# A change to a kernel

A Trainium2 kernel in Tile. Each change is traced through the code before it is run; then its result is given, and at the end why.

## The inputs

From the reference program:

~~~python
D_MODEL = 1024
BATCH = 1
SEQ = 512
DEPTH = 1
HEAD_DIM = 64
FOX_HEADS = 8
MOBA_HEADS = 8
FOX_WIDTH = FOX_HEADS * HEAD_DIM
MOBA_WIDTH = MOBA_HEADS * HEAD_DIM
ROPE_DIM = HEAD_DIM // 4
ROPE_THETA = 500000.0
FOX_Q_BLOCK = 128
FOX_FORGET_BIAS = 2.0
MOBA_BLOCK = 256
MOBA_TOPK = 3
MOBA_Q_CHUNK = 32
RMS_EPS = 1e-6
IN_SPLITS = (FOX_WIDTH, FOX_WIDTH, FOX_WIDTH, FOX_WIDTH,
             MOBA_WIDTH, MOBA_WIDTH, MOBA_WIDTH, MOBA_WIDTH,
             D_MODEL, D_MODEL, FOX_HEADS)
IN_WIDTH = 4 * FOX_WIDTH + 4 * MOBA_WIDTH + 2 * D_MODEL + FOX_HEADS
kernel_name = "fox_moba_gated_hybrid"
_drawn_inputs = setup_inputs
def setup_inputs(seed: int = 0) -> dict:
    key = jax.random.key(seed)
    ks = jax.random.split(key, 12)
    f32 = jnp.float32
    x = jax.random.normal(ks[0], (BATCH, SEQ, D_MODEL), f32)
    norm_g = 1.0 + 0.02 * jax.random.normal(ks[1], (DEPTH, D_MODEL), f32)
    w_in = jax.random.normal(ks[2], (DEPTH, D_MODEL, IN_WIDTH), f32) * D_MODEL ** -0.5
    b_f = FOX_FORGET_BIAS + 0.1 * jax.random.normal(ks[3], (DEPTH, FOX_HEADS), f32)
    b_gate = 0.02 * jax.random.normal(ks[4], (DEPTH, 2, D_MODEL), f32)
    fox_q_g = 1.0 + 0.02 * jax.random.normal(ks[5], (DEPTH, HEAD_DIM), f32)
    fox_k_g = 1.0 + 0.02 * jax.random.normal(ks[6], (DEPTH, HEAD_DIM), f32)
    moba_q_g = 1.0 + 0.02 * jax.random.normal(ks[7], (DEPTH, HEAD_DIM), f32)
    moba_k_g = 1.0 + 0.02 * jax.random.normal(ks[8], (DEPTH, HEAD_DIM), f32)
    w_fox = jax.random.normal(ks[9], (DEPTH, FOX_WIDTH, D_MODEL), f32) * FOX_WIDTH ** -0.5
    w_moba = jax.random.normal(ks[10], (DEPTH, MOBA_WIDTH, D_MODEL), f32) * MOBA_WIDTH ** -0.5
    w_out = jax.random.normal(ks[11], (DEPTH, D_MODEL, D_MODEL), f32) * D_MODEL ** -0.5
    return {"x": x, "norm_g": norm_g, "w_in": w_in, "b_f": b_f, "b_gate": b_gate,
            "fox_q_g": fox_q_g, "fox_k_g": fox_k_g, "moba_q_g": moba_q_g,
            "moba_k_g": moba_k_g, "w_fox": w_fox, "w_moba": w_moba, "w_out": w_out}
def setup_inputs(seed=0):
    import zlib
    import numpy as np
    out = dict(_drawn_inputs(seed))
    spreads = {}
    factors = {'norm_g': 8.0,
     'b_f': 6.431,
     'b_gate': 8.0,
     'fox_q_g': 8.0,
     'fox_k_g': 8.0,
     'moba_q_g': 8.0,
     'moba_k_g': 8.0}
    for name, (base, spread) in spreads.items():
        noise = np.random.default_rng([zlib.crc32(name.encode()), seed]).standard_normal(out[name].shape)
        drawn = base * np.exp(spread * noise) if base else spread * noise
        out[name] = __import__('jax').numpy.asarray(drawn.astype(out[name].dtype))
    for name, factor in factors.items():
        out[name] = (out[name] * factor).astype(out[name].dtype)
    return out
~~~

## The kernel

This version passes the check below. Parts that the changes do not touch are left out, as marked.

~~~python
from contextlib import ExitStack
import concourse.bass as bass
import concourse.tile as tile
from concourse import mybir
from concourse._compat import with_exitstack
F32 = mybir.dt.float32
F32R = mybir.dt.float32r
F16 = mybir.dt.float16
AF = mybir.ActivationFunctionType
OP = mybir.AluOpType
AX = mybir.AxisListType
P = 128
S = 512
D = 1024
NT = S // P
KT = D // P
HD = 64
CW = 256
EPS = 1e-6
PSC = 16384.0
NEG = -3.0e38
WARM = 9
WR = 4
C_NG, C_BG, C_FQ, C_FK, C_MQ, C_MK, C_BF, C_GQ, C_GK, C_END = 0, 8, 24, 25, 26, 27, 28, 36, 52, 68
@with_exitstack
def fox_moba_kernel(ctx: ExitStack, tc, xT, x, w_in, w_fl, w_fox, w_moba, w_out, cst, rope, out):
    nc = tc.nc
    V, A, G, T = nc.vector, nc.scalar, nc.gpsimd, nc.tensor
    con = ctx.enter_context(tc.tile_pool(name="con", bufs=1))
    sb = ctx.enter_context(tc.tile_pool(name="sb", bufs=1))
    dr = ctx.enter_context(tc.tile_pool(name="dr", bufs=1, space=bass.MemoryType.DRAM))
    ps = ctx.enter_context(tc.tile_pool(name="ps", bufs=1, space=bass.MemoryType.PSUM))
    stage = {}
    def enter(name):
        if stage:
            stage.pop("guard").__exit__(None, None, None)
        stage["guard"] = tc.tile_pool(name=name, bufs=1, reuse_waits="tile")
        stage["pool"] = stage["guard"].__enter__()
    def t2(tag, bufs, name, shape=(P, 512), dt=F32):
        pool = stage["pool"] if tag in ("qs", "ys") else sb
        return pool.tile(list(shape), dt, name=name, tag=tag, bufs=bufs)
    def pst(tag, bufs, name):
        return ps.tile([P, 512], F32, name=name, tag=tag, bufs=bufs)
    def pj(name):
        return pst("pj", 2, name)
    def tp(name):
        return pst("tp", 3, name)
    XT, RAW = {}, {}
    def first_loads():
        def xt(eng, k):
            XT[k] = t2("y", 15, f"xt{k}")
            eng.dma_start(out=XT[k], in_=xT[:, k, :])
        def w(k0, k1):
            j = k0 // 2
            if j not in RAW:
                RAW[j] = sb.tile([P, 4, CW], F32, name=f"wr_qk{j}", tag="wr", bufs=WR)
            for c, nm in enumerate(("fqa", "fka")):
                nc.sync.dma_start(out=RAW[j].rearrange("p (k c) w -> p k c w", c=2)[:, k0 - 2 * j:k1 - 2 * j, c, :],
                                  in_=w_in[COLS[nm] // CW, :, k0:k1, :])
        nc.scalar.dma_start(out=cs, in_=cst)
        AFTER = {0: ((0, 1),), 1: ((1, 2), (2, 3)), 2: ((3, 4),), 3: ((4, 6),), 5: ((6, 8),)}
# ... lines 62 to 66 left out
    COLS = {}
# ... lines 68 to 76 left out
    cs = con.tile([P, C_END], F32, name="cs")
    rp = con.tile([P, NT, 32], F32, name="rp")
    wfl = con.tile([P, KT, 8], F32, name="wfl")
    def col(c, n=1):
        return cs[:, c:c + n]
    ident = con.tile([P, P], F32, name="ident")
    mask = con.tile([P, 512], F32, name="mask")
    enter("start")
    first_loads()
    triU = stage["pool"].tile([P, P], F32, name="triU")
    ones = stage["pool"].tile([P, P], F32, name="ones")
# ... lines 88 to 91 left out
    A.activation(wsc, wsc, AF.Square)
    wps = pst("tp", 3, "warm_ps")
    for i in range(WARM):
        T.matmul(wps.rearrange("p (n c) -> p n c", c=P), warm, warm[:, None, :].to_broadcast([P, 4, P]), start=True, stop=True)
    G.memset(ones, 1.0)
    G.affine_select(ident, ones, pattern=[[1, P]], compare_op=OP.is_equal, fill=0.0,
# ... lines 98 to 103 left out
    def last_on(engine):
        return next(i for i in reversed(nc.cur_bb.bb.instructions) if i.engine == engine)
    def behind(engine=mybir.EngineType.DVE):
        return tc.issue_after(last_on(engine))
    Gh = con.tile([P, KT, S], F32R, name="Gh")
    Gl = con.tile([P, KT, S], F32R, name="Gl")
    Z = {}
    def split_x(*ks):
        for k in ks:
            Z[k] = [stage["pool"].tile([P, S], F32R, name=f"Z{hl}{k}") for hl in "hl"]
            for c in (slice(0, 256), slice(256, S)) if k == 0 else (slice(0, S),):
                xt = XT[k][:, c]
                zh, zl = (z[:, c] for z in Z[k])
                A.activation(zh, xt, AF.Copy, scale=col(C_NG + k))
                with behind():
                    V.scalar_tensor_tensor(zl, xt, col(C_NG + k), zh.bitcast(F32), op0=OP.mult, op1=OP.subtract)
    chunks = {}
    def split(src, n, name, half=False):
        hi = sb.tile([P, 4, 264], F32R, name=f"wh_{name}", tag="wh", bufs=4)
        lo = sb.tile([P, 4, 264], F32R, name=f"wl_{name}", tag="wl", bufs=4)
        A.activation(hi[:, :, 0:n], src, AF.Copy)
        for eng, q in ((V, slice(0, 2)), (G, slice(2, 4))) if half else ((V, slice(0, 4)),):
            eng.tensor_tensor(out=lo[:, q, 0:n], in0=src[:, q], in1=hi[:, q, 0:n].bitcast(F32), op=OP.subtract)
        return hi, lo
    def load_fl(name, c0, hf):
        raw = sb.tile([P, 4, CW], F32, name=f"wr_{name}{hf}", tag="qk", bufs=4)
        nc.sync.dma_start(out=raw, in_=w_in[c0 // CW, :, 4 * hf:4 * hf + 4, :])
        hi, lo = split(raw, CW, f"{name}{hf}")
        f = wfl[:, 4 * hf:4 * hf + 4, :]
        A.activation(hi[:, :, CW:264], f, AF.Copy)
        V.tensor_tensor(out=lo[:, :, CW:264], in0=f, in1=hi[:, :, CW:264].bitcast(F32), op=OP.subtract)
        chunks.setdefault(name, []).append((hi, lo))
    def first_split(j, pieces):
        wide = "p (k c) -> p k c"
        raw = RAW[j].rearrange("p a b -> p (a b)").rearrange(wide, c=512)
        hi, lo = (sb.tile([P, 4, 264], F32R, name=f"w{q}_qk{j}", tag=f"w{q}", bufs=4)
                  .rearrange("p a b -> p (a b)")[:, 0:1024].rearrange(wide, c=512) for q in "hl")
        for ks, c, on_v, xs in pieces:
# ... lines 142 to 148 left out
            split_x(*xs)
        chunks.setdefault("qk", []).append((hi, lo))
    def joint():
        banks = [pst(tag, 2 if tag == "pj" else 3, f"qk_{i}") for i, tag in enumerate(("pj", "pj", "lg", "lg"))]
        for kk in range(KT):
            hi, lo = (w[:, kk % 2] for w in chunks["qk"][kk // 2])
            zh, zl = Z[kk]
            for c in (slice(0, CW), slice(CW, 512)) if kk < 2 else (slice(0, 512),):
                for t in range(NT):
                    st = slice(t * P, (t + 1) * P)
                    for i, (z, w) in enumerate(((zh, hi), (zh, lo), (zl, hi))):
                        T.matmul(banks[t][:, c], z[:, st], w[:, c], start=(kk == 0 and c.start == 0 and i == 0),
                                 stop=(kk == KT - 1 and i == 2), skip_group_check=True)
        return banks
    HALF = [False]
    loads, preps, first_prep = [], [], {}
    done = {"loads": 0, "preps": 0}
    def pump(i):
        while True:
            j = done["loads"]
            if j < len(loads) and (j < WR or loads[j - WR][1] < done["preps"] - loads[j][2]):
                loads[j][0]()
                done["loads"] += 1
            elif done["preps"] < len(preps) and done["preps"] <= i + 3:
                preps[done["preps"]]()
                done["preps"] += 1
            else:
                return
    def stream(name):
# ... lines 178 to 187 left out
        for hf in range(cnt):
            raw = {}
            def load(hf=hf, raw=raw):
                raw[0] = sb.tile([P, 4, CW], F32, name=f"wr_{name}{hf}", tag="wr", bufs=WR)
                (nc.gpsimd if soft else nc.sync).dma_start(out=raw[0], in_=w[n, :, 4 * hf:4 * hf + 4, :])
            def prep(hf=hf, raw=raw):
                chunks.setdefault(name, []).append(split(raw[0], CW, f"{name}{hf}", HALF[0] and name[1] in "qkvz"))
            loads.append((load, len(preps), int(soft)))
            preps.append(prep)
    ms2 = con.tile([P, NT, 2], F32, name="ms2")
    mm = con.tile([P, NT], F32, name="mm")
    r = con.tile([P, NT], F32, name="r")
    e2 = con.tile([P, NT], F32, name="e2")
    mh = con.tile([P, 8], F32, name="mh")
    def x_stats():
        G.memset(mh, -0.5)
        for t in range(NT):
            for hf in range(2):
                xt = t2("u", 4, f"x{t}{hf}") if t == NT - 1 else t2("y", 15, f"x{t}{hf}")
                nc.sync.dma_start(out=xt, in_=x[t * P:(t + 1) * P, hf * 512:(hf + 1) * 512])
                A.activation(xt, xt, AF.Square, accum_out=ms2[:, t, hf:hf + 1])
        V.tensor_add(mm, ms2[:, :, 0], ms2[:, :, 1])
        V.tensor_scalar(mm, mm, 1.0 / D, EPS, op0=OP.mult, op1=OP.add)
        V.tensor_scalar(e2, mm, EPS, None, op0=OP.mult)
        G.tensor_tensor(out=r, in0=mm, in1=mh[:, :NT], op=OP.pow)
    rbc = stage["pool"].tile([P, S], F32, name="rbc")
    def norm_row():
        p = pst("lg", 3, "p_rbc")
        for t in range(NT):
            T.transpose(p[:, t * P:(t + 1) * P], r[:, t:t + 1].to_broadcast([P, P]), ident)
        A.activation(rbc, p, AF.Copy)
    def normalise(*ks):
        for k in ks:
            V.scalar_tensor_tensor(XT[k], XT[k], col(C_NG + k), rbc, op0=OP.mult, op1=OP.mult)
            A.activation(Gh[:, k, :], XT[k], AF.Copy)
            V.tensor_tensor(out=Gl[:, k, :], in0=XT[k], in1=Gh[:, k, :].bitcast(F32), op=OP.subtract)
    HT = S // 2
    S_dram = [dr.tile([P, 4, 2, HT], F32, name=f"s_dram{i}") for i in range(2)]
    S_AT = {"S3": (0, 0), "S2": (0, 1), "S1": (1, 0), "S4": (1, 1)}
    SB = []
    def make_sums(k):
        a, b = XT[k], XT[k + 4]
        f0, f1 = (t2("y", 15, "sum_f") for _ in range(2))
        s3, s2, s1, s4 = f0[:, 0:HT], f0[:, HT:S], f1[:, 0:HT], f1[:, HT:S]
        for o, x, y, op in ((s3, a[:, 0:HT], a[:, HT:S], OP.subtract), (s1, a[:, HT:S], b[:, HT:S], OP.add),
                            (s2, s1, a[:, 0:HT], OP.subtract), (s4, b[:, 0:HT], s2, OP.subtract)):
            V.tensor_tensor(out=o, in0=x, in1=y, op=op)
        def store():
            for d, f in zip(S_dram, (f0, f1)):
                G.dma_start(out=d[:, k], in_=f.rearrange("p (s t) -> p s t", t=HT))
        return store
    def load_sums():
        for i in range(2):
            lo, hi = (stage["pool"].tile([P, 4, 2, HT], F32R, name=f"S{i}{hl}") for hl in "lh")
            SB.append([hi, lo])
            nc.gpsimd.dma_start(out=SB[i][1].bitcast(F32), in_=S_dram[i])
    def split_sum(what):
        i, j = S_AT[what]
        hi, lo = (x[:, :, j] for x in SB[i])
        A.activation(hi, lo.bitcast(F32), AF.Copy)
        V.tensor_tensor(out=lo, in0=lo.bitcast(F32), in1=hi.bitcast(F32), op=OP.subtract)
    def left(what, k):
        if what[0] == "S":
            i, j = S_AT[what]
            return [x[:, k, j] for x in SB[i]]
        t, kk = int(what[1]) - 1, 4 * (int(what[2]) - 1) + k
        return [x[:, kk, t * HT:(t + 1) * HT] for x in (Gh, Gl)]
    QN, VT = {}, {}
    xf = con.tile([P, NT, 8], F32, name="xf")
    def mm3(o, pairs, lo_first=False):
        n = len(pairs)
        for i, (a, b) in enumerate(pairs):
            T.matmul(o, a, b, start=(i == 0), stop=(i == n - 1))
    def unit_mm(p, name, t, hfs=(0, 1), first=True, last=True):
        n = CW
        for hf in hfs:
            hi, lo = chunks[name][hf]
            for k in range(4):
                kk = 4 * hf + k
                st = slice(t * P, (t + 1) * P)
                T.matmul(p[:, :n], Gh[:, kk, st], hi[:, k, :n], start=(kk == 0), stop=False)
                T.matmul(p[:, :n], Gh[:, kk, st], lo[:, k, :n], start=False, stop=False)
                T.matmul(p[:, :n], Gl[:, kk, st], hi[:, k, :n], start=False, stop=(kk == KT - 1))
    def evac_qk(p, name, t):
        if name not in QN:
            QN[name] = sb.tile([P, NT, CW], F32, name=f"qn_{name}", tag="qk", bufs=4)
        A.activation(QN[name][:, t, :], p[:, :CW], AF.Copy)
        if t % 2:
            norm_qk(name, slice(t - 1, t + 1))
            if name[0] == "m":
                do_rope(name, slice(t - 1, t + 1))
    def norm_qk(name, ts):
        qn = QN[name][:, ts, :]
        sq = t2("u", 4, "sq", (P, 2, CW))
        ss = sb.tile([P, 2, 4], F32, name="ss", tag="ss", bufs=4)
        ff = sb.tile([P, 2, 4], F32, name="ff", tag="ff", bufs=4)
        A.activation(sq, qn, AF.Square)
        V.tensor_reduce(out=ss, in_=sq.rearrange("p t (h d) -> p t h d", d=HD), axis=AX.X, op=OP.add)
        if name in ("fqa", "fka"):
            V.scalar_tensor_tensor(ss, ss, 1.0 / HD, e2[:, ts, None].to_broadcast([P, 2, 4]), op0=OP.mult, op1=OP.add)
        else:
            V.tensor_scalar(ss, ss, 1.0 / HD, EPS, op0=OP.mult, op1=OP.add)
        f2 = ff.rearrange("p t h -> p (t h)")
        G.tensor_tensor(out=f2, in0=ss.rearrange("p t h -> p (t h)"), in1=mh, op=OP.pow)
        q3 = qn.rearrange("p t (h d) -> p (t h) d", d=HD)
        G.tensor_tensor(out=q3, in0=q3, in1=f2[:, :, None].to_broadcast([P, 8, HD]), op=OP.mult)
    ones4 = con.tile([4, P], F32, name="ones4")
    V.memset(ones4, 1.0)
    VS, SV = {}, {}
    def evac_v(p, name, t):
        if not t:
            both = sb.tile([P, 2, NT * CW], F32, name=f"v_{name}", tag="v", bufs=2)
            VS[name] = both[:, 0, :].rearrange("p (t c) -> p t c", c=CW)
            VT[name] = both[:, 1, :].bitcast(F16).rearrange("p (t h d) -> p t h d", h=4, d=P)
        v = VS[name][:, t, :]
        if name == "fva":
            rt = r[:, t:t + 1]
            A.activation(v, p[:, :CW], AF.Copy, scale=rt)
            V.scalar_tensor_tensor(xf[:, t, :], p[:, CW:264], rt, col(C_BF, 8), op0=OP.mult, op1=OP.add)
            return
        A.activation(v, p[:, :CW], AF.Copy)
        if t == NT - 1:
            split_v(name)
    def split_v(name):
        mx, m4, dg = (sb.tile([n, c], F32, name=f"{nm}_{name}", tag=nm, bufs=2)
                      for nm, n, c in (("vmx", P, 4), ("vm4", 4, 2), ("vdg", 4, 4)))
        sv = SV[name] = sb.tile([P, 4], F32, name=f"sv_{name}", tag="sv", bufs=2)
        vs = VS[name].rearrange("p t (h d) -> p h t d", d=HD)
        V.tensor_reduce(out=mx, in_=vs, axis=AX.XY, op=OP.max, apply_absolute_value=True)
        p = tp("p_mx")
        T.transpose(p[:4, :P], mx, ident)
        V.tensor_reduce(out=m4[:, 0:1], in_=p[:4, :P], axis=AX.X, op=OP.max)
        V.tensor_scalar(m4[:, 1:2], m4[:, 0:1], 1.0e-30, 1.0 / PSC, op0=OP.max, op1=OP.mult)
        V.reciprocal(m4[:, 0:1], m4[:, 1:2])
        V.tensor_scalar(dg, ident[:4, :4], m4[:, 0:1], None, op0=OP.mult)
        T.matmul(p[:, P:P + 4], ones4, dg, start=True, stop=True)
        V.tensor_copy(sv, p[:, P:P + 4])
        for h in range(4):
            hi, lo = (VT[name][:, :, h, q * HD:(q + 1) * HD] for q in range(2))
            A.activation(hi, vs[:, h], AF.Copy, scale=sv[:, h:h + 1])
            V.scalar_tensor_tensor(lo, vs[:, h], sv[:, h:h + 1], hi, op0=OP.mult, op1=OP.subtract)
    CA = {}
    def rope_tables():
        nc.sync.dma_start(out=rp, in_=rope)
        for nm, c in (("mq", C_GQ), ("mk", C_GK)):
            tab = con.tile([P, NT, 32], F32, name=f"tab_{nm}")
            g = col(c, 16)
            G.tensor_tensor(out=tab[:, :, 0:16], in0=rp[:, :, 0:16],
                            in1=g[:, None, :].to_broadcast([P, NT, 16]), op=OP.mult)
            G.tensor_tensor(out=tab[:, :, 16:24], in0=rp[:, :, 16:24],
                            in1=g[:, None, 8:16].to_broadcast([P, NT, 8]), op=OP.mult)
            G.tensor_tensor(out=tab[:, :, 24:32], in0=rp[:, :, 24:32],
                            in1=g[:, None, 0:8].to_broadcast([P, NT, 8]), op=OP.mult)
            CA[nm] = tab
    def do_rope(name, ts):
        qn = QN[name][:, ts, :].rearrange("p t (h d) -> p t h d", d=HD)
        tab = CA[name[:2]]
        ra = stage["pool"].tile([P, 2, 4, 16], F32, name="ra", tag="ra", bufs=2)
        rb = stage["pool"].tile([P, 2, 4, 16], F32, name="rb", tag="rb", bufs=1)
        G.tensor_tensor(out=ra, in0=qn[:, :, :, 0:16],
                        in1=tab[:, ts, None, 0:16].to_broadcast([P, 2, 4, 16]), op=OP.mult)
        G.tensor_tensor(out=rb[:, :, :, 0:8], in0=qn[:, :, :, 8:16],
                        in1=tab[:, ts, None, 16:24].to_broadcast([P, 2, 4, 8]), op=OP.mult)
        G.tensor_tensor(out=rb[:, :, :, 8:16], in0=qn[:, :, :, 0:8],
                        in1=tab[:, ts, None, 24:32].to_broadcast([P, 2, 4, 8]), op=OP.mult)
        G.tensor_tensor(out=qn[:, :, :, 0:16], in0=ra, in1=rb, op=OP.add)
    def first_v(name, tags, at, then):
# ... lines 355 to 368 left out
    def unit(name, t):
        def go():
            p = pj(f"pj_{name}{t}")
            unit_mm(p, name, t)
            if name[1] == "v":
                evac_v(p, name, t)
            else:
                evac_qk(p, name, t)
        return go
    def tr_mm(p, name, c):
        cc = slice(c * P, (c + 1) * P)
        for hf in range(2):
            hi, lo = chunks[name][hf]
            for k in range(4):
                kk = 4 * hf + k
                gh, gl = Z[kk] if name[0] == "f" else (Gh[:, kk, :], Gl[:, kk, :])
                T.matmul(p, hi[:, k, cc], gh, start=(kk == 0), stop=False)
                T.matmul(p, hi[:, k, cc], gl, start=False, stop=False)
                T.matmul(p, lo[:, k, cc], gh, start=False, stop=(kk == KT - 1))
    ZS = {}
    def unit_z(name, c):
        def go():
            p = (tp if name == "fzb" else pj)(f"pz_{name}{c}")
            tr_mm(p, name, c)
            z = t2("y", 15, f"zs_{name}{c}")
            s = t2("y", 15, "sg") if name == "mzb" else t2("u", 4, "sg")
            if name[0] == "f":
                V.tensor_tensor(out=z, in0=p, in1=rbc, op=OP.mult)
                A.activation(s, z, AF.Tanh, scale=0.5)
                V.scalar_tensor_tensor(z, s, 1.0, z, op0=OP.add, op1=OP.mult)
            else:
                A.activation(s, p, AF.Tanh, scale=0.5)
                V.scalar_tensor_tensor(z, s, 1.0, p, op0=OP.add, op1=OP.mult)
            ZS[name[0], 2 * (name[2] == "b") + c] = z
        return go
    LR = con.tile([64, S], F32R, name="LR")
    KLt, Q2t = {}, {}
    def zero_kl():
        for o in range(2):
            Q2t[o] = stage["pool"].tile([P, S], F32R, name=f"Q2{o}")
        for b in range(2):
            for o in range(2):
                KLt.setdefault(o, []).append(stage["pool"].tile([P, S], F32R, name=f"KL{o}{b}"))
        for o in range(2):
            rows = slice(HD, P) if o == 0 else slice(0, HD)
            for tl in KLt[o] + [Q2t[o]]:
                G.memset(tl[rows, :].bitcast(F32), 0.0)
    FG = []
    def forget_exp():
        f2 = xf.rearrange("p t h -> p (t h)")
        FG.extend(stage["pool"].tile([P, NT * 8], F32, name=f"fg_{i}") for i in range(7))
        na, e = FG[:2]
        V.tensor_scalar(na, f2, -1.0, None, op0=OP.mult)
        V.tensor_tensor(out=na, in0=na, in1=f2, op=OP.min)
        A.activation(e, na, AF.Exp)
    def forget():
# ... lines 425 to 427 left out
        pre = stage["pool"].tile([P, NT, 8], F32, name="fg_pre")
        V.tensor_scalar(d, e, 2.0, None, op0=OP.add)
        V.reciprocal(d, d)
        V.tensor_tensor(out=s, in0=e, in1=d, op=OP.mult)
        V.tensor_tensor(out=s2, in0=s, in1=s, op=OP.mult)
        V.tensor_scalar(acc, s2, 1.0 / 17, None, op0=OP.mult)
        for k in (15, 13, 11, 9, 7, 5, 3):
            V.scalar_tensor_tensor(acc, acc, 1.0 / k, s2, op0=OP.add, op1=OP.mult)
        V.scalar_tensor_tensor(acc, acc, 1.0, s, op0=OP.add, op1=OP.mult)
        V.tensor_scalar(lf, f2, 0.0, None, op0=OP.min)
        V.scalar_tensor_tensor(lf, acc, -2.0, lf, op0=OP.mult, op1=OP.add)
        l3 = lf.rearrange("p (t h) -> p t h", h=8)
        V.memset(pre[:, 0, :], 0.0)
        for t in range(1, NT):
            V.tensor_tensor(out=pre[:, t, :], in0=pre[:, t - 1, :], in1=l3[:, t - 1, :], op=OP.add)
        return lambda: forget_sums(lf, pre)
    def forget_sums(lf, pre):
        n = NT * 8
        pc = tp("p_c")
        T.matmul(pc[:, :n], triU, lf, start=True, stop=False)
        T.matmul(pc[:, :n], ones, pre.rearrange("p t h -> p (t h)"), start=False, stop=True)
        c8 = stage["pool"].tile([P, NT, 8], F32, name="c8")
        ch = stage["pool"].tile([P, NT, 8], F32R, name="ch")
        cl = stage["pool"].tile([P, NT, 8], F32R, name="cl")
        V.tensor_scalar(c8, pc[:, :n].rearrange("p (t h) -> p t h", h=8), 8.0, None, op0=OP.mult)
        V.tensor_copy(ch, c8)
        V.tensor_tensor(out=cl, in0=c8, in1=ch.bitcast(F32), op=OP.subtract)
# ... lines 455 to 458 left out
        V.tensor_copy(c4[:, :, 24:32], cl.bitcast(F32))
        V.tensor_scalar(c4[:, :, 32:40], ch.bitcast(F32), -1.0, None, op0=OP.mult)
        V.tensor_scalar(c4[:, :, 40:48], cl.bitcast(F32), -1.0, None, op0=OP.mult)
        return lambda: forget_rows(c4)
    def forget_rows(c4):
        pl = tp("p_LR")
        for t in range(NT):
            T.transpose(pl[:64, t * P:(t + 1) * P], c4[:, t, :], ident)
        A.activation(LR, pl[:64, :], AF.Copy)
    def moba_begin():
        for o in range(2):
            rows = slice(HD, HD + 32) if o == 0 else slice(0, 32)
            for tl in KLt[o]:
                G.memset(tl[rows, :].bitcast(F32), 0.0)
    Y = {}
    mkn = con.tile([P, 16, 4], F32, name="negm")
    rs = con.tile([P, 16, 4], F32, name="rsum")
    ri = con.tile([P, 16, 4], F32, name="rinv")
    R_dram = dr.tile([16, NT, P], F32, name="r_dram")
    def attn_group(br, half, gq, gk):
# ... lines 479 to 483 left out
        st = {}
        def Tr(pr):
            def go():
                pq, pk = tp("p_qT"), tp("p_kT")
                for t in range(NT):
                    T.transpose(pq[:, t * P:(t + 1) * P], qn[:, t, pr * P:(pr + 1) * P], ident)
                for t in range(NT):
                    T.transpose(pk[:, t * P:(t + 1) * P], kn[:, t, pr * P:(pr + 1) * P], ident)
                for o in range(2):
                    h = 2 * pr + o
                    me, ot = (slice(0, HD), slice(HD, P)) if o == 0 else (slice(HD, P), slice(0, HD))
                    qs = t2("qs", 4, "QS", dt=F32R)
                    kh = t2("qs", 4, "KH", dt=F32R)
                    kl = KLt[o][pr]
                    A.activation(qs[me, :], pq[me, :], AF.Copy, scale=gq[me, :])
                    V.scalar_tensor_tensor(qs[ot, :], pq[me, :], gq[me, :], qs[me, :].bitcast(F32),
                                           op0=OP.mult, op1=OP.subtract)
                    A.activation(kh[me, :], pk[me, :], AF.Copy, scale=gk[me, :])
                    if direct:
                        A.activation(kh[ot, :], pk[me, :], AF.Copy, scale=gk[me, :])
                    else:
                        nc.scalar.dma_start(out=kh[ot, :].bitcast(F32), in_=kh[me, :].bitcast(F32))
                    V.scalar_tensor_tensor(kl[me, :], pk[me, :], gk[me, :], kh[me, :].bitcast(F32),
                                           op0=OP.mult, op1=OP.subtract)
                    q2 = qs
                    if fox:
                        q2 = Q2t[o]
                        lr = slice(HD, HD + 4) if o == 0 else slice(0, 4)
                        hh = hb + h
                        nc.sync.dma_start(out=q2[lr, :].bitcast(F32), in_=LR[hh:32:8, :].bitcast(F32))
                        nc.sync.dma_start(out=kl[lr, :].bitcast(F32), in_=LR[32 + hh:64:8, :].bitcast(F32))
                        if direct:
                            V.tensor_copy(q2[me, :], qs[me, :].bitcast(F32))
                        else:
                            nc.scalar.dma_start(out=q2[me, :].bitcast(F32), in_=qs[me, :].bitcast(F32))
                    st[h] = (qs, kh, kl, q2)
            return go
        def Aa(h):
            def go():
                qs, kh, kl, q2 = st[h]
                hh = hb + h
                ths = {}
                for both in ((0, 2), (1,), (3,)):
                    n = P * sum(i + 1 for i in both)
                    pt = pst("lg", 3, "lg")
                    c = 0
                    for i in both:
                        m = P * (i + 1)
                        lg = pt[:, c:c + m]
                        qt = slice(i * P, (i + 1) * P)
                        T.matmul(lg, qs[:, qt], kh[:, :m], start=True, stop=False)
                        T.matmul(lg, q2[:, qt], kl[:, :m], start=False, stop=True)
                        V.tensor_tensor_reduce(lg, lg, mask[:, 512 - m:512], -0.125, 3.0e38,
                                               op0=OP.add, op1=OP.min, accum_out=mkn[:, hh, i:i + 1])
                        A.activation(lg, lg, AF.Exp, bias=mkn[:, hh, i:i + 1], scale=-1.0,
                                     accum_out=rs[:, hh, i:i + 1])
                        c += m
                    ph = stage["pool"].tile([P, 2, n], F16, name=f"h{both[0]}", tag=f"h{both[0]}", bufs=1)
                    th = stage["pool"].tile([P, 2, n // P, P], F16, name=f"t{both[0]}", tag=f"t{both[0]}", bufs=3)
                    A.activation(ph[:, 0, :], pt[:, :n], AF.Copy, scale=PSC)
                    V.scalar_tensor_tensor(ph[:, 1, :], pt[:, :n], PSC, ph[:, 0, :], op0=OP.mult, op1=OP.subtract)
                    nc.sync.dma_start_transpose(out=th.rearrange("p q j t -> p (q j) t"), in_=ph.rearrange("p q n -> p (q n)"))
                    for i in both:
                        ths[i] = th[:, :, (1 if i == 2 else 0):, :]
                st[h] = ths
                if h % 2:
                    inverse_sums(h // 2)
                if h == 3:
                    sums_in(0)
            return go
        def inverse_sums(pr):
            h0 = hb + 2 * pr
            sums = rs[:, h0:h0 + 2, :]
            V.tensor_tensor(out=sums, in0=sums, in1=SV[f"{br}v{half}"][:, 2 * pr:2 * pr + 2, None].to_broadcast([P, 2, NT]),
                            op=OP.mult)
            V.reciprocal(ri[:, h0:h0 + 2, :], sums)
        def sums_out(pr):
            h0 = hb + 2 * pr
            p = tp("p_ri")
            T.transpose(p[:8, :P], ri[:, h0:h0 + 2, :].rearrange("p h t -> p (h t)"), ident)
            rt = sb.tile([8, P], F32, name="rinv_t", tag="rinv_t", bufs=1)
            A.activation(rt, p[:8, :P], AF.Copy, scale=0.5 / PSC)
            A.dma_start(out=R_dram[h0:h0 + 2].rearrange("h t p -> (h t) p"), in_=rt)
        def sums_in(pr):
            rb = st["r", pr] = (t2("u", 4, "rinv_bc") if last and pr else
                                stage["pool"].tile([P, S], F32, name="rinv_bc", tag="rinv_bc", bufs=1))
            for o in range(2):
                A.dma_start(out=rb[o * HD:(o + 1) * HD, :],
                            in_=R_dram[hb + 2 * pr + o].rearrange("t p -> (t p)").partition_broadcast(HD))
        def Bb(h):
            def go():
                ths, vt = st[h], VT[f"{br}v{half}"]
                o = h % 2
                pv = tp("pv")
                for i in range(NT):
                    qt = slice(i * P, (i + 1) * P)
                    for j in range(i + 1):
                        vj = vt[:, j, h, :]
                        hi, lo = (ths[i][:, q, j, :] for q in range(2))
                        with behind(mybir.EngineType.PE) if not i else ExitStack():
                            T.matmul(pv[:, qt], vj, hi, start=(j == 0), stop=False, skip_group_check=True)
                        T.matmul(pv[:, qt], vj, lo, start=False, stop=(j == i), skip_group_check=True)
                pr = h // 2
                if o == 0:
                    st["y", pr] = t2("u", 4, "ypair") if last and pr else t2("ys", 1, "ypair")
                y = st["y", pr]
                me, ot = (slice(0, HD), slice(HD, P)) if o == 0 else (slice(HD, P), slice(0, HD))
                sh = t2("u", 4, "ysh")
                A.activation(sh[me, :], pv[ot, :], AF.Copy)
                V.tensor_tensor(out=y[me, :], in0=pv[me, :], in1=sh[me, :], op=OP.add)
                if o == 0:
                    sums_out(pr)
                elif pr:
                    sums_in(1)
            return go
        def Yp(pr):
            def go():
                y = st["y", pr]
                gp = 2 * (half == "b") + pr
                yh = t2("y", 15, f"yh{br}{gp}", dt=F32R)
                yl = t2("y", 15, f"yl{br}{gp}", dt=F32R)
                zr = st["r", pr]
                G.tensor_tensor(out=zr, in0=ZS[br, gp], in1=zr, op=OP.mult)
                V.tensor_tensor(out=y, in0=y, in1=zr, op=OP.mult)
                A.activation(yh, y, AF.Copy)
                V.tensor_tensor(out=yl, in0=y, in1=yh.bitcast(F32), op=OP.subtract)
                Y[br, gp] = (yh, yl)
            return go
        return {"Tr": [Tr(0), Tr(1)], "A": [Aa(h) for h in range(4)], "B": [Bb(h) for h in range(4)], "Y": [Yp(0), Yp(1)]}
    FS, MG = {}, {}
    def br_mm(p, name, br, c):
        hi, lo = chunks[name][0]
        cc = slice(c * P, (c + 1) * P)
        for k in range(4):
            yh, yl = Y[br, k]
            T.matmul(p, hi[:, k, cc], yh, start=(k == 0), stop=False)
            T.matmul(p, hi[:, k, cc], yl, start=False, stop=False)
            T.matmul(p, lo[:, k, cc], yh, start=False, stop=(k == 3))
    def unit_f(i, c):
        def go():
            j = 2 * i + c
            p = pj(f"pf{j}")
            br_mm(p, f"wf{i}", "f", c)
            if j == 0:
                f = sb.tile([P, 4, S], F32, name="f03", tag="v", bufs=2)
                FS[0], FS[1] = f[:, 0:2, :], f[:, 2:4, :]
            elif j in (4, 6):
                FS[j // 2] = sb.tile([P, 2, S], F32, name=f"f{j}", tag="qk", bufs=4)
            A.activation(FS[i][:, c, :], p, AF.Copy)
        return go
    SG = {}
    PRODUCTS = (("A11", 1), ("A12", 2), ("S3", 3), ("S2", 1), ("S1", 1), ("A22", 3), ("S4", 1))
    groups = {}
    def group(name):
# ... lines 638 to 640 left out
        R, B = {}, {}
        base = len(preps)
        def sub(o, a, b):
            V.tensor_tensor(out=o, in0=a, in1=b, op=OP.subtract)
        def load(key, nm, hf):
            def go():
                R[key] = sb.tile([P, 4, CW], F32, name=f"wr_{nm}{hf}", tag="wr", bufs=WR)
                nc.sync.dma_start(out=R[key], in_=w_in[COLS[nm] // CW, :, 4 * hf:4 * hf + 4, :])
            return go
        def prep(n):
            def go():
                if n == 2:
                    sub(R["11"], R["12"], R["11"])
                    sub(R["12"], R["22"], R["12"])
                elif n == 3:
                    sub(R["12"], R["22"], R["11"])
                elif n == 5:
                    sub(R["21"], R["21"], R["12"])
                key = ("11", "21", "12", "12", "11", "21", "22")[n]
                B[n] = split(R[key], CW, f"{name}{n}")
            return go
        for key, nm, hf, last in (("11", wa, 0, 4), ("21", wa, 1, 5), ("12", wb, 0, 5), ("22", wb, 1, 6)):
            loads.append((load(key, nm, hf), base + last, 0))
        preps.extend(prep(n) for n in range(7))
        def product(n):
            what, b = PRODUCTS[n]
            if n < 3:
                st[b] = pst(("pj", "tp", "tp")[b - 1], (2, 3, 3)[b - 1], f"pb{b}_{name}")
            p = st[b]
            hi, lo = B[n]
            for c in range(2):
                o = p[:, c * HT:(c + 1) * HT]
                cc = slice(c * P, (c + 1) * P)
                for k in range(4):
                    lh, ll = left(what, k)
                    T.matmul(o, hi[:, k, cc], lh, start=(n < 3 and c == 0 and k == 0), stop=False,
                             skip_group_check=True)
                    T.matmul(o, hi[:, k, cc], ll, start=False, stop=False, skip_group_check=True)
                    T.matmul(o, lo[:, k, cc], lh, start=False, stop=(k == 3), skip_group_check=True)
        def two(a):
            return a.rearrange("p (c t) -> p c t", t=HT)
        def keep(n, b):
            st["e", n] = stage["pool"].tile([P, S], F32, name=f"e{n}_{name}", tag="e", bufs=3)
            A.activation(st["e", n], st[b], AF.Copy)
        def add(u, half, n, b):
            V.tensor_tensor(out=u[:, :, half * HT:(half + 1) * HT], in0=two(st[b]), in1=two(st["e", n]), op=OP.add)
        def evac(n):
            if n == 0:
                if ga or i == 0:
                    u = [sb.tile([P, 2, S], F32, name=f"u{name}{q}", tag="qk", bufs=4) for q in range(2)]
                else:
                    v4 = sb.tile([P, 4, S], F32, name=f"u{name}", tag="v", bufs=2)
# ... lines 693 to 722 left out
        def unit(n):
            def go():
                product(n)
                evac(n)
            return go
        groups[name] = [unit(n) for n in range(7)]
    def unit_m(i, c):
        def go():
            merge_a(i, c)
            merge_b(i, c)
        return go
    def merge_a(i, c):
        if True:
            j = 2 * i + c
            p = pj(f"pm{j}")
            br_mm(p, f"wm{i}", "m", c)
            u = SG[i][:, c, :]
            V.tensor_tensor(out=u, in0=p, in1=u, op=OP.mult)
            V.tensor_tensor(out=u, in0=u, in1=FS[i][:, c, :], op=OP.add)
    def merge_b(i, c):
        if True:
            j = 2 * i + c
            u = SG[i][:, c, :]
            n = HT if j < 4 else S
            tiles = [stage["pool"].tile([P, S], F32R, name=f"mg{j}{q}", tag="mg", bufs=6) if i % 2
                     else t2("y", 15, f"mg{j}{q}", dt=F32R) for q in range(n // HT)]
            mh_, ml_ = (tiles[0][:, 0:HT], tiles[0][:, HT:S]) if j < 4 else tiles
            A.activation(mh_, u[:, 0:n], AF.Copy)
            V.tensor_tensor(out=ml_, in0=u[:, 0:n], in1=mh_.bitcast(F32), op=OP.subtract)
            MG[j] = (mh_, ml_)
    O_AT = {"S3": (0, HT), "S1": (0, 0), "S2": (4, 0), "S4": (4, HT)}
    def so(what, hl):
        k, c = O_AT[what]
        return (Gh, Gl)[hl][:, k:k + 4, c:c + HT]
    SF = {}
    def sum_o(m, what):
        a, b = SG[m], SG[m + 2]
        x, y, op = {"S1": (a[:, :, HT:S], b[:, :, HT:S], OP.add), "S2": (SF.get((m, "S1")), a[:, :, 0:HT], OP.subtract),
                    "S4": (b[:, :, 0:HT], SF.get((m, "S2")), OP.subtract),
                    "S3": (a[:, :, 0:HT], a[:, :, HT:S], OP.subtract)}[what]
        f = SF[m, what] = stage["pool"].tile([P, S], F32, name=f"so_{what}{m}", tag="sf", bufs=4).rearrange("p (k t) -> p k t", t=HT)
        V.tensor_tensor(out=f, in0=x, in1=y, op=op)
    def parts_o(m, what):
        f = SF[m, what]
        hi, lo = (so(what, q)[:, 2 * m:2 * m + 2, :] for q in range(2))
        A.activation(hi, f, AF.Copy)
        V.tensor_tensor(out=lo, in0=f, in1=hi.bitcast(F32), op=OP.subtract)
    O_PRODUCTS = (("A11", "11", 1), ("A12", "21", 2), ("S4", "22", 4), ("S3", "T3", 3), ("S2", "T2", 1),
                  ("S1", "T1", 1), ("A22", "T4", 3))
    def group_o():
        R, B, b, e = {}, {}, {}, {}
        base = len(preps)
        def src(key, c):
            k0, n0 = 4 * (int(key[0]) - 1) + 2 * c, 2 * (int(key[1]) - 1)
            return w_out[n0:n0 + 2, :, k0:k0 + 2, :].rearrange("n p k c -> p n (k c)")
        def wide(t):
            return t.rearrange("p a b -> p (a b)")[:, 0:1024]
        def dst(key, c):
            return wide(R[key, c]).rearrange("p (n k) -> p n k", n=2)
        def load(key, c, pool=sb):
            tag, bufs = ("wr", WR) if pool is sb else ("wx", 4)
            R[key, c] = pool.tile([P, 4, CW], F32, name=f"wr_o{key}{c}", tag=tag, bufs=bufs)
            nc.sync.dma_start(out=dst(key, c), in_=src(key, c))
        def minus(key, c, plus):
            A.activation(R[key, c], R[key, c], AF.Copy, scale=-1.0)
            G.dma_start(out=dst(key, c), in_=src(plus, c), accum_op=OP.add)
        def sub(key, c, x, y):
            V.tensor_tensor(out=wide(R[key, c]), in0=wide(R[x, c]), in1=wide(R[y, c]), op=OP.subtract)
        def prep(n, c):
            def go():
                key = ("11", "21", "22", "12", "22", "11", "21")[n]
                if (n, c) == (2, 0):
                    hi, lo = (stage["pool"].tile([P, 4, CW], F32R, name=f"w{q}_o{n}{c}") for q in "hl")
                else:
                    hi, lo = (sb.tile([P, 4, 264], F32R, name=f"w{q}_o{n}{c}", tag=f"w{q}", bufs=4) for q in "hl")
                A.activation(wide(hi), wide(R[key, c]), AF.Copy)
                V.tensor_tensor(out=wide(lo), in0=wide(R[key, c]), in1=wide(hi).bitcast(F32), op=OP.subtract)
                B[n, c] = [wide(t).rearrange("p (n k c) -> p n k c", n=2, c=CW) for t in (hi, lo)]
                if n == 0:
                    minus("11", c, "12")
            return go
        for key in ("11", "21"):
            for c in range(2):
                loads.append((lambda key=key, c=c: load(key, c), base + 13, 0))
        groups["prep"] = lambda n, cs=(0, 1): [prep(n, c)() for c in cs]
        def late_loads():
            for key in ("22", "12"):
                for c in range(2):
                    load(key, c, stage["pool"])
            for c in range(2):
                minus("12", c, "22")
        def left_o(what, k, t):
            if what[0] == "S":
                return [so(what, q)[:, k, t * P:(t + 1) * P] for q in range(2)]
            t0 = HT * (int(what[1]) - 1) + t * P
            return [z[:, t0:t0 + P] for z in MG[4 * (int(what[2]) - 1) + k]]
        def product(n):
            what, _, at = O_PRODUCTS[n]
            new = at not in b
            if new:
                b[at] = [pst(tg, nb, f"po{at}{t}") for t, (tg, nb) in enumerate(
                    {1: (("lg", 3), ("lg", 3)), 2: (("tp", 3), ("tp", 3)), 3: (("pj", 2), ("pj", 2), ("tp", 3)),
                     4: (("tp", 3), ("lg", 3))}[at])]
            for t, c in ((0, slice(0, 2)),) + (((1, slice(0, 1)), (1, slice(1, 2))) if at == 3 else ((1, slice(0, 2)),)):
                o = b[at][t + c.start].rearrange("p (n c) -> p n c", n=2)[:, 0:c.stop - c.start, :]
                for k in range(4):
                    hi, lo = B[n, k // 2]
                    gh, gl = left_o(what, k, t)
                    r = k % 2
                    T.matmul(o, gh, hi[:, c, r, :], start=(new and k == 0), stop=False, skip_group_check=True)
                    T.matmul(o, gh, lo[:, c, r, :], start=False, stop=False, skip_group_check=True)
                    T.matmul(o, gl, hi[:, c, r, :], start=False, stop=(k == 3), skip_group_check=True)
        def keep(at, tq, cq):
            e[at] = sb.tile([P, 2, S], F32, name=f"eo{at}", tag="qk", bufs=4)
            for t in range(2):
                if at == 3 and t:
                    for c in range(2):
                        A.activation(e[at][:, t, c * CW:(c + 1) * CW], b[at][t + c][:, :CW], AF.Copy)
                else:
                    A.activation(e[at][:, t, :], b[at][t], AF.Copy)
                t0 = tq * HT + t * P
                G.dma_start(out=e[at][:, t, :], in_=x[t0:t0 + P, cq * 512:(cq + 1) * 512], accum_op=OP.add)
        def result(bb, ee, tq, cq, parts=1):
            for t in range(2):
                o = t2("u", 4, "ot")
                t0 = tq * HT + t * P
                n = 512 // (parts if t else 1)
                for c in range(0, 512, n):
                    V.tensor_tensor(out=o[:, c:c + n], in0=b[bb][t + 1][:, :n] if c else b[bb][t][:, :n], in1=e[ee][:, t, c:c + n], op=OP.add)
                    eng = nc.scalar if c == 0 else nc.sync
                    eng.dma_start(out=out[t0:t0 + P, cq * 512 + c:cq * 512 + c + n], in_=o[:, c:c + n])
# ... lines 854 to 870 left out
        groups["product"], groups["evac"] = product, evac
        groups["sub"] = lambda *key: [sub(key[0], c, *key[1:]) for c in range(2)]
        groups["WO"] = late_loads
    order = ["fqa", "fka", "fva", "fza", "fzb", "fqb", "fkb", "fvb", "mqa", "mka", "mva", "mza", "mqb", "mkb", "mvb", "mzb", "wf0", "wf1", "wf2", "wf3",
             "GA0", "GA1", "GB0", "wm0", "wm2",
             "GB1", "wm1", "wm3", "WO"]
    for nm in order[3:]:
        stream(nm)
    def units(name):
        k = name[:2]
        if k[0] == "G":
            return groups[name]
        if k == "wf":
            return [unit_f(int(name[2]), c) for c in range(2)]
        if k == "wm":
            i = int(name[2])
            return [unit_m(i, c) if i % 2 == 0 else (lambda c=c: merge_a(i, c)) for c in range(2)]
        if k[1] == "z":
            return [unit_z(name, c) for c in range(2)]
        return [unit(name, t) for t in range(4)]
    def filler(names):
        res = []
        for nm in names:
            for n, u in enumerate(units(nm)):
                def go(i=first_prep[nm] + (n if nm[0] == "G" else 0), u=u):
                    pump(i)
                    u()
                res.append(go)
        return res
    def inter(a, b):
        n, m = len(a), len(b)
        ia = ib = 0
        while ia < n or ib < m:
            if ib >= m or (ia < n and ia * m <= ib * n):
                a[ia]()
                ia += 1
            else:
                b[ib]()
                ib += 1
    def seq(names):
        for u in filler(names):
            u()
    k0, k1, wide = slice(0, 1), slice(1, 2), slice(0, 512)
    first_split(0, [(k, c, not c.start, () if c.start else (k.start,)) for k in (k0, k1) for c in (slice(0, CW), slice(CW, 512))])
    first_split(1, ((k0, wide, False, (2,)), (k1, wide, False, (3,))))
    for j in range(2, 4):
        first_split(j, ((slice(0, 2), wide, False, (2 * j, 2 * j + 1)),))
    nc.sync.dma_start(out=wfl, in_=w_fl)
    for hf in range(2):
        load_fl("fva", COLS["fva"], hf)
    b1 = joint()
    x_stats()
    for t in range(NT):
        evac_qk(b1[t], "fqa", t)
        evac_qk(b1[t][:, CW:512], "fka", t)
    b2 = first_v("fva", (("tp", 3), ("tp", 3), ("tp", 3), ("lg", 3)), 5, norm_row)
    for t in range(NT):
        evac_v(b2[t], "fva", t)
# ... lines 929 to 945 left out
    plan = (("f", "a", C_FQ, C_FK, ["fkb", "fvb", "mqa"]),
            ("f", "b", C_FQ, C_FK, ["mka", "mva", "mza"]),
            ("m", "a", C_MQ, C_MK, ["mqb", "mkb", "mvb"]),
            ("m", "b", C_MQ, C_MK, ["mzb", "wf0", "wf1", "wf2", "wf3"]))
    old, new = {}, attn_group("f", "a", col(C_FQ), col(C_FK))
    new["Tr"][0]()
    for n in range(4):
        nxt = {}
        def following(n=n, nxt=nxt):
            br, half, cq, ck = plan[n + 1][:4]
            if n == 1:
                moba_begin()
            nxt.update(attn_group(br, half, col(cq), col(ck)))
            nxt["Tr"][0]()
        fill = (fq[2:] if n == 0 else []) + filler(plan[n][4])
        if n == 0:
            for k in range(4):
                store = []
                def with_sums(u=fill[3 * k + 2], k=k, store=store):
                    u()
                    with behind():
                        store.append(make_sums(k))
                def with_store(u=fill[3 * k + 3], store=store):
                    u()
                    store[0]()
                fill[3 * k + 2], fill[3 * k + 3] = with_sums, with_store
        (A0, A1, A2, A3), (B0, B1, B2, B3), (Y0, Y1) = (new[k] for k in "ABY")
        if n == 0:
            body = [A0, A1, new["Tr"][1], A2, B0, A3, B1, Y0]
        else:
            body = [A0, old["B"][2], A1, old["B"][3], old["Y"][1], new["Tr"][1], A2, B0, A3, B1, Y0]
        if n < 3:
            inter(body + [following], fill)
        else:
            F = iter(fill)
            for u in (A0, F, old["B"][2], A1, F, old["B"][3], old["Y"][1], new["Tr"][1], A2, F, B0, A3, F, F, B1, Y0,
                      F, F, F, B2, F, F, B3):
                (next(F) if u is F else u)()
        old, new = new, nxt
    enter("gates")
    load_sums()
    fill = filler(["GA0", "GA1", "GB0"])
    for n, u in enumerate(fill):
        if not n:
            split_sum("S3")
        u()
        if n < 3:
            split_sum(("S2", "S1", "S4")[n])
        if n == 2:
            old["Y"][1]()
    seq(["wm0", "wm2", "GB1"])
    enter("end")
    groups["WO"]()
    prep, product, evac, sub, result = (groups[k] for k in ("prep", "product", "evac", "sub", "out"))
    m1, m3 = filler(["wm1"]), filler(["wm3"])
    if True:
        m1[0]()
        prep(0)
        m1[1]()
# ... lines 1005 to 1051 left out
        evac(6)
    stage.pop("guard").__exit__(None, None, None)
def _layout(inputs):
    import numpy as np
# ... lines 1056 to 1062 left out
    cst[:, C_FQ] = np.tile(a["fox_q_g"].reshape(HD), 2)
    cst[:, C_FK] = np.tile(a["fox_k_g"].reshape(HD), 2)
    for c, cg, nm in ((C_MQ, C_GQ, "moba_q_g"), (C_MK, C_GK, "moba_k_g")):
        g = a[nm].reshape(HD)
        cst[:, c] = np.tile(np.concatenate([np.ones(16, f), g[16:]]), 2)
        cst[:, cg:cg + 16] = g[None, :16]
    cst[:, C_BF:C_BF + 8] = a["b_f"].reshape(1, 8)
    inv = (f(500000.0) ** (-np.arange(0, 8, dtype=f) * f(2.0) / f(16))).astype(f)
    ang = (np.arange(S, dtype=f)[:, None] * inv[None, :]).astype(f)
    cos, sin = np.cos(ang).astype(f), np.sin(ang).astype(f)
    tab = np.concatenate([cos, cos, -sin, sin], axis=1)
    rope = tab.reshape(NT, P, 32).transpose(1, 0, 2)
    def pack(w):
        k, n = w.shape[0] // P, w.shape[1] // CW
        return w.reshape(k, P, n, CW).transpose(2, 1, 0, 3)
# ... lines 1078 to 1084 left out
_OUTS = [((S, D), "float32")]
def kernel(**inputs):
# ... lines 1087 to 1093 left out
    for name, a in _layout(inputs).items():
        arrays[f"in_{name}_dram"] = a
        args.append(nc.dram_tensor(f"in_{name}_dram", a.shape, _mybir.dt.from_np(a.dtype), kind="ExternalInput").ap())
    for i, (shape, dtype) in enumerate(_OUTS):
        dt = _mybir.dt.from_np(_np.dtype(dtype))
        args.append(nc.dram_tensor(f"out_{i}_dram", shape, dt, kind="ExternalOutput").ap())
    with _tile.TileContext(nc, schedule_with_timeline_sim=True) as tc:
        fox_moba_kernel(tc, *args)
    r = _run(nc, [arrays], core_ids=[0])
    return r.results[0]["out_0_dram"].reshape(1, S, D)
~~~

## The check

Each version is built for the chip and then run in the instruction-level simulator with its race detector on. The run must end, and the outputs must be finite and agree with the reference within bounds. A version can fail by a data race, a semaphore race, a deadlock, NaN or inf, wrong values, a read of memory that it has not written, or a refusal by the build. The simulator fills memory that was never written with NaN and refuses most reads of bytes that still belong to an earlier tile. Tile gives a tile its slot at its first write; tiles of one tag take their slots in the order in which the code first writes them, while other ready work may be reordered; a deadlock over slots is found when the kernel is built. The race detector takes semaphore waits and drains, with what follows from them, as order. Queue order serves between TensorE's matmuls and transposes, except in the row-tile case below; on another engine it does not order a compute instruction's write after an earlier compute instruction's read, whatever the distance. It also counts as data races, when nothing orders them, two engines on one PSUM bank and 32-partition quadrant, reads included; two matmuls from different row tiles of one tiling mode into one bank and quadrant; and two Pool instructions in which different Q7 cores both read or both write the same 16 partitions, the cores being counted from each operand's start partition. A wait on an engine's compute instruction covers its earlier compute instructions. Most reads of SBUF or PSUM bytes last written under another tensor's name are refused, padding included.

## Change 1, to the kernel above

~~~diff
--- before.py
+++ after.py
@@ -293,7 +293,7 @@
         G.tensor_tensor(out=q3, in0=q3, in1=f2[:, :, None].to_broadcast([P, 8, HD]), op=OP.mult)
     ones4 = con.tile([4, P], F32, name="ones4")
     V.memset(ones4, 1.0)
-    VS, SV = {}, {}
+    VS, SV, later = {}, {}, []
     def evac_v(p, name, t):
         if not t:
             both = sb.tile([P, 2, NT * CW], F32, name=f"v_{name}", tag="v", bufs=2)
@@ -314,14 +314,19 @@
         sv = SV[name] = sb.tile([P, 4], F32, name=f"sv_{name}", tag="sv", bufs=2)
         vs = VS[name].rearrange("p t (h d) -> p h t d", d=HD)
         V.tensor_reduce(out=mx, in_=vs, axis=AX.XY, op=OP.max, apply_absolute_value=True)
+        later.append(lambda: scale_v(name, mx, m4, dg, sv, vs))
+    def scale_v(name, mx, m4, dg, sv, vs):
         p = tp("p_mx")
         T.transpose(p[:4, :P], mx, ident)
         V.tensor_reduce(out=m4[:, 0:1], in_=p[:4, :P], axis=AX.X, op=OP.max)
         V.tensor_scalar(m4[:, 1:2], m4[:, 0:1], 1.0e-30, 1.0 / PSC, op0=OP.max, op1=OP.mult)
         V.reciprocal(m4[:, 0:1], m4[:, 1:2])
         V.tensor_scalar(dg, ident[:4, :4], m4[:, 0:1], None, op0=OP.mult)
-        T.matmul(p[:, P:P + 4], ones4, dg, start=True, stop=True)
-        V.tensor_copy(sv, p[:, P:P + 4])
+        later.append(lambda: parts_v(name, dg, sv, vs))
+    def parts_v(name, dg, sv, vs):
+        p = tp("p_sv")
+        T.matmul(p[:, :4], ones4, dg, start=True, stop=True)
+        V.tensor_copy(sv, p[:, :4])
         for h in range(4):
             hi, lo = (VT[name][:, :, h, q * HD:(q + 1) * HD] for q in range(2))
             A.activation(hi, vs[:, h], AF.Copy, scale=sv[:, h:h + 1])
@@ -894,7 +899,10 @@
             for n, u in enumerate(units(nm)):
                 def go(i=first_prep[nm] + (n if nm[0] == "G" else 0), u=u):
                     pump(i)
+                    step = later.pop(0) if later else None
                     u()
+                    if step:
+                        step()
                 res.append(go)
         return res
     def inter(a, b):
~~~

### Trace

1. The hunks, in order.
   - Hunk 1 adds a list `later` beside `VS, SV`. It touches no memory.
   - Hunk 2 cuts `split_v` into three parts. `split_v` keeps the four small tiles (`vmx` [128,4], `vm4` [4,2], `vdg` [4,4], `sv` [128,4], each bufs=2) and the max reduce. `scale_v` does the transpose, the maximum over heads, the reciprocal and `dg`, in a `tp` bank. `parts_v` takes a second `tp` tile `p_sv`, does the `ones4` matmul into columns 0:4, copies into `sv`, and writes the F16 halves in `VT[name]`.
   - Hunk 3 makes each filler closure pop at most one entry of `later` before `u()` and run it after `u()`.

2. Operands of the new pieces. `T.matmul(p[:, :4], ones4, dg, start=True, stop=True)` has K=4, M=128, N=4 and writes 16 bytes per partition of one bank. `V.tensor_copy(sv, p[:, :4])` reads exactly those columns, with a single PSUM input and an SBUF output. The transpose still writes `p[:4, :P]`, and the max reads the same region. Before, the matmul went to columns 128:132 of the transpose bank; it now has a bank of its own. Its `start=True` clears bits and overwrites, as the Trainium skill's PSUM page says of `first_mm`, so no stale sum enters. These operands are legal.

3. PSUM slots. Does the extra `tp` tile, one of three slots, trap anything? `p_mx` is last read by the `tensor_reduce` into `m4`, within `scale_v`. `p_sv` is last read by the `tensor_copy`, within `parts_v`. Neither reader needs a later `tp` tile, so both slots come free without a cycle.

4. Closures. The lambdas bind `name, mx, m4, dg, sv, vs` as locals of one call, so there is no late binding across names. `dg` is written in `scale_v` before `parts_v` reads it, because `parts_v` is appended only at the end of `scale_v`. The chain for one name is ordered.

5. Step timing. If `split_v` runs inside `u()` of filler f, the pop of filler f has already happened. `scale_v` therefore runs after the unit of f+1, and `parts_v` after the unit of f+2. Two more fillers are needed before `sv` and `VT` are written. The readers of `sv` are `inverse_sums(pr)`, called by `Aa(1)` and `Aa(3)`. The readers of `VT` are the `Bb` units.

6. The name `fva`: `evac_v` returns early for it, so its `split_v` call must lie in lines left out (929 to 945). How many fillers follow that call is unseen. In the printed loop at n=0, `inter` has 9 and 14 entries: A0, then 14<=0 fails and fill 0 runs, 14<=9 fails and fill 1 runs, 14<=18 holds and A1 runs. Two fillers precede A1 there, which is enough for two steps if the queue holds only this chain. Nothing is charged to this place.

7. The name `fvb`, n=0: fill is two of `fq`, then fkb at 2..5, fvb at 6..9, mqa at 10..13. `evac_v` at t=3 is fill 9. Fill 10 runs `scale_v` and fill 11 runs `parts_v`. Fill 11 is wrapped by `with_sums`, whose `u()` finishes before `with behind()` opens, so `parts_v` is outside that block. The first reader is A1 of n=1, later in the code. This one closes.

8. The name `mva`, n=1: fill is mka 0..3, mva 4..7, mza 8..9. t=3 is fill 7, `scale_v` comes with fill 8, and `parts_v` with fill 9, the last one. The list is empty when n=2 begins, and A1 of n=2 reads `SV["mva"]` after its write. This closes, with no filler of n=1 to spare.

9. The name `mvb`, n=2: fill is mqb 0..3, mkb 4..7, mvb 8..11, twelve entries. The body has 11 entries plus `following`, also twelve. The test `ia * m <= ib * n` is 12*ia <= 12*ib, so the calls alternate: a0, b0, a1, b1, and so on to a11 (`following`), b11. The mvb t=3 unit is b11, the last call of the loop. It calls `split_v("mvb")`, which creates the `sv` tile, stores it in `SV["mvb"]` and appends `scale_v`. At the end of n=2 `later` holds that one entry and `sv` has no write.

10. n=3: does the fixed order give two fillers before the first reader? The tuple begins `A0, F, old["B"][2], A1, F, old["B"][3]`.
    - A0 has h=0, so `if h % 2` is false and nothing reads `sv`.
    - The first F is mzb unit 0: it pops `scale_v`, runs `u()`, then `scale_v`, which writes `m4` and `dg` and appends `parts_v`.
    - `old["B"][2]` reads `VT["mva"]` only.
    - A1 has h=1, so `inverse_sums(0)` runs: `in1=SV[f"{br}v{half}"][:, 2 * pr:2 * pr + 2, None]` is `SV["mvb"][:, 0:2]`.
    - The second F pops `parts_v`, which holds `V.tensor_copy(sv, p[:, :4])`, the only write of that tile.
    
    The read is thus issued before the tile's first write. Only one F stands before A1, where two are needed.

11. Could something else write `sv` earlier, or reorder the pair? `SV["mvb"]` is a fresh tile per call, tag `sv`, bufs=2; its predecessors carry other names (`sv_fvb`, `sv_mva`). `pump` runs loads and preps, not `later`, and the printed `later.pop` is the only consumer. Dependencies follow the traced order, so the read becomes an access with no producer, and the later `tensor_copy` becomes a write after it, which cannot be moved in front. A tile gets its slot at its first write, so at the read it has no bytes of its own. This follows from printed lines whatever the schedule.

12. The remaining place is `VT["mvb"]`. It is written with the second F of n=3. B0 comes after `old["B"][3]`, Y1, Tr1, A2 and a third F, so its matmuls read written halves. `Aa(3)` also comes after the second F.

13. Weighing. The operands, banks and names `fvb` and `mva` hold. The certain fault is `inverse_sums(0)` of the last group reading `sv_mvb` one filler before `parts_v` writes it. No schedule avoids it. NaN in `ri` or wrong numbers would be consequences; the unwritten read comes first. The forecast is a refusal as a read of memory never written.

Verdict before the run: it reads memory that it has not written, or goes out of bounds (chance of passing: 3 in 100).

### Result

The version read memory that it had not written, or went out of bounds.

~~~text
RuntimeError: Attempt to read data for sbuf tensor sv_mvb_3096 (id: 426) accessed memory that's potentially conflicting with
  - sv_fvb_1460 (line 314, id: 225)
~~~

## Trying a fix

Step 10 found this fault. The refused tensor `sv_mvb_3096` (id 426) is the tile that `inverse_sums(0)` reads in A1; line 314, on the message's second line, belongs to `sv_fvb_1460` (id 225), the earlier tile whose bytes lie there. A second filler must precede A1.

~~~diff
--- before.py
+++ after.py
@@ -987,5 +987,5 @@
         else:
             F = iter(fill)
-            for u in (A0, F, old["B"][2], A1, F, old["B"][3], old["Y"][1], new["Tr"][1], A2, F, B0, A3, F, F, B1, Y0,
+            for u in (A0, F, old["B"][2], F, A1, old["B"][3], old["Y"][1], new["Tr"][1], A2, F, B0, A3, F, F, B1, Y0,
                       F, F, F, B2, F, F, B3):
                 (next(F) if u is F else u)()
~~~

The second F now runs `parts_v` before A1, so `sv_mvb` is written before `inverse_sums(0)` reads it. The tuple still holds ten F for ten fillers. A1 takes no `y`, `tp` or `pj` tile and the moved filler takes no `lg` tile, so the order of first writes within each of these tags stands. The main risk is the `fva` chain, whose start is in left-out lines: its own early read could still show. Chance of passing: 88 in 100.

The patched version passed the check.

The run confirms that `sv_mvb` is written before A1. It was not run on a chip. The patch cures the fault and gives up only the place of one `mzb` unit between A1 and `old["B"][3]`. "A second filler must precede A1" is too strong: only `parts_v` must. Popping `later` after `u()` would, by the code, also bring it there. The doubt over `fva` rested on left-out lines; no fault showed.

## Why change 1 failed

The rule that decides the case comes from the check: most reads of bytes that still belong to an earlier tile are refused, this `tensor_tensor`'s among them, and a tile gets its slot at its first write. Tag `sv` has bufs=2, so by the code the third and fourth tiles of the tag meet bytes of earlier ones. Before the change `split_v` wrote `sv` within the same unit that put it in `SV`, so no reader could come between.

By the code a chip would be harmed (not run). The sums of heads 0 and 1 would be multiplied by fvb's scales while `VT["mvb"]` is scaled by its own.

The trace in hindsight. The forecast was right. Step 10 decided it, on the two-filler count of step 5 and the 12-against-12 alternation of step 9, all of which recount correctly. Step 13's "as a read of memory never written" is inexact: the message reports a conflict with an earlier tile's bytes. Step 1's "maximum over heads" is also wrong: the reduce over `p[:4, :P]` takes, for each head, the maximum over the 128 partitions; nothing in the verdict depends on it. Steps 6 and 7 rest on left-out lines: "fill is two of `fq`" and the 14 entries are guesses, since `fq` is not printed. The place of the fva call is unseen too. The patched version passes with the rounds before n=3 unchanged, so the doubts about `fva`, `fvb` and `mva`, and about the new `tp` tile, are closed for the simulator.

To carry over. When a helper that fills a shared tile is cut into parts popped one per later call, count the pops between the call that registers the tile and its first reader in each round, above all where the registering call ends one round and a hand-written order begins the next.
